# A change to a kernel

A Trainium2 kernel in raw Bass. Each change is traced through the code before it is run; then its result is given, and at the end why.

## The inputs

From the reference program:

~~~python
D_MODEL = 1024
BATCH = 1
SEQ = 256
DEPTH = 1
DEC_BATCH = 8
DEC_SEQ = 1
PAST_LEN = 2048
PAGE_SIZE = 128
HEAD_DIM = 64
ATT_HEADS = 8
ATT_W = ATT_HEADS * HEAD_DIM
MEM_HEADS = 4
MEM_W = MEM_HEADS * HEAD_DIM
CONV_W = D_MODEL // 4
MIX_W = ATT_W + CONV_W + MEM_W
PROJ_W = 3 * ATT_W + MEM_W + 3 * CONV_W
N_MEM = 256
CONV_K = 3
MOBA_BLOCK = 256
MOBA_TOPK = 3
Q_BLOCK = 128
N_EXPERTS = 32
TOP_K = 4
D_FF = D_MODEL
SWIGLU_LIMIT = 7.0
SWIGLU_ALPHA = 1.702
EXPERT_BLOCK = 128
LN_EPS = 1e-5
DN_ALPHA = (2 * DEPTH) ** 0.25
DN_BETA = (8 * DEPTH) ** -0.25
kernel_name = 'moba_shortconv_memxattn_moe_step'
~~~

The reference program's inputs, by name, type and shape:

~~~text
x_prompt: float32 [1, 256, 1024]
x_sample: float32 [8, 1, 1024]
cache_k: float32 [1, 160, 128, 8, 64]
cache_v: float32 [1, 160, 128, 8, 64]
cache_mem_k: float32 [1, 8, 256, 4, 64]
cache_mem_v: float32 [1, 8, 256, 4, 64]
state_conv: float32 [1, 8, 2, 256]
page_table: int32 [8, 16]
mem_prompt: float32 [1, 256, 1024]
w_in: float32 [1, 1024, 2560]
w_mem_kv: float32 [1, 1024, 512]
w_conv: float32 [1, 3, 256]
g_mix: float32 [1, 1024]
w_out: float32 [1, 1024, 1024]
ln1_g: float32 [1, 1024]
ln1_b: float32 [1, 1024]
w_router: float32 [1, 1024, 32]
b_router: float32 [1, 32]
w_gate_up: float32 [1, 32, 1024, 2048]
b_gate_up: float32 [1, 32, 2048]
w_down: float32 [1, 32, 1024, 1024]
b_down: float32 [1, 32, 1024]
ln2_g: float32 [1, 1024]
ln2_b: float32 [1, 1024]
~~~

## The kernel

This version passes the check below. Parts that the changes do not touch are left out, as marked.

~~~python
from contextlib import ExitStack
import concourse.bass as bass
from concourse import mybir
ALU = mybir.AluOpType
ACT = mybir.ActivationFunctionType
AX = mybir.AxisListType
F32 = mybir.dt.float32
BF16 = mybir.dt.bfloat16
I32 = mybir.dt.int32
U32 = mybir.dt.uint32
BIG = 1.0e30
PARTS = 128
# ... lines 13 to 19 left out
def layer_kernel(nc, x_prompt, x_sample, cache_k, cache_v, cache_mem_k, cache_mem_v, state_conv, page_table,
# ... lines 21 to 24 left out
    D = x_prompt.shape[2]
    NP = x_prompt.shape[1]
    NS = x_sample.shape[0]
    T = NP + NS
    KC = D // PARTS
    HD = 64
    HEADS = cache_k.shape[3]
    MHEADS = cache_mem_k.shape[3]
    AW = HEADS * HD
    MW = MHEADS * HD
    NMEM = mem_prompt.shape[1]
    PAGES = page_table.shape[1]
# ... lines 37 to 41 left out
    E = w_router.shape[2]
    FF = w_down.shape[2]
    TOPK = 4
# ... lines 45 to 47 left out
    MAX_BLOCKS = E + (T * TOPK) // (SLOTS + 1)
    ENTRIES = MAX_BLOCKS + 2
    STEPS = 1 + T // SLOTS
    HALF = D // 2
    QUARTER = D // 4
    DK = FF // (2 * PARTS)
    STAGED = 3
# ... lines 55 to 65 left out
    with ctx:
# ... lines 67 to 71 left out
        gate_up_w = sb("gate_up_w", [PARTS, KC, 2 * FF])
        down_w = sb("down_w", [PARTS, KC, D])
        RA = sb("pages_a", [PARTS, PAGES * AW])
        RB = sb("pages_b", [PARTS, PAGES * AW + AW])
        ring = [RA, RB[:, 0:PAGES * AW]]
        x_rows = sb("x_rows", [PARTS, 3, D])
        x_cols = sb("x_cols", [PARTS, KC, T])
        work = sb("work", [PARTS, 2 * KC * NMEM + 32])
# ... lines 80 to 90 left out
        bank = [ctx.enter_context(nc.psum_tensor(f"bank{i}", [PARTS, 512], F32))[:, :] for i in range(8)]
        used = {"c": 0, "s": 0}
        def const(n, rows=PARTS):
# ... lines 94 to 97 left out
        def scratch(n, rows=PARTS):
# ... lines 99 to 141 left out
        o_cols = x_cols
        bias_left = gate_up_w[0:3 * E, 3, :]
# ... lines 144 to 152 stand in the diff
            rb["n"] += n
            assert rb["n"] <= PAGES * AW + AW
            return RB[0:rows, a:a + n]
        xg = part_b(HALF)
        xg_t = part_b(HALF).rearrange("p (j h s) -> p j h s", j=4, h=2)
        gate_v, up_v, sig_v, hid = part_b(QUARTER), part_b(QUARTER), part_b(QUARTER), part_b(QUARTER)
        hid_t = part_b(2 * PARTS).rearrange("p (r g s) -> p r g s", r=2, g=GROUPS)
        quad_rows = part_b(D)
        slot_hot = part_b(3 * PAIR).rearrange("p (c s) -> p c s", c=3)
        slot_weight_t, last_weight_t = part_b(T), part_b(T)
# ... lines 163 to 174 stand in the diff
        weight_parts = pick_room.rearrange("p (t k) -> p t k", k=TOPK)
        weight_hot = pick_room[:, 0:3 * TOPK * E].rearrange("p (c k e) -> p c k e", c=3, k=TOPK)
# ... lines 177 to 186 stand in the diff
        final = ((bank[6], bank[7]), (bank[0], bank[4]), (bank[2], bank[3]))
        down_tiles = down_flat.rearrange("p (k n) -> p k n", k=DK)
        down_part = work[:, 4 * AW:5 * AW]
        down_rows = down_flat.rearrange("p (k r n) -> p k r n", k=DK, r=2)
        ident = const(PARTS)
# ... lines 192 to 243 left out
        w4 = scratch(3 * TOPK).rearrange("p (c k) -> p c k", c=3)
        w4s = scratch(3)
# ... lines 246 to 252 left out
        slot4 = scratch(3 * TOPK).rearrange("p (c k) -> p c k", c=3)
# ... lines 254 to 265 left out
        block_iota = small[0:1, at_blocks:at_blocks + ENTRIES]
# ... lines 267 to 270 left out
        router_in, ln2_in, bias_in = sem("router_in"), sem("ln2_in"), sem("bias_in")
        down_bias_in = sem("down_bias_in")
        sum_ready, sum_added = sem("token_columns_ready"), sem("token_columns_added")
        sums_zeroed, moe_ready, pieces_ready = sem("sums_zeroed"), sem("moe_rows_ready"), sem("bias_pieces")
        left_ready, weight_ready = sem("bias_left"), sem("slot_weights")
        weights_picked, rows_numbered = sem("slot_weights_picked"), sem("block_rows_numbered")
        tokens_spread, spread_kept = sem("token_slots_spread"), sem("token_slots_kept")
        tokens_ready = sem("token_slots_and_weights")
        mem_scored, mem_kv_in, page_rows_ready = sem("mem_keys_scored"), sem("mem_kv_in"), sem("page_rows_ready")
        consts_made, const_ready = sem("constants_made"), sem("const_ready")
# ... lines 281 to 290 left out
        x1_ready, x1t_ready, x1t_copied = sem("x1_ready"), sem("x1_turned"), sem("x1_turned_copied")
        lg_ready, so_ready, own_ready = sem("router_logits"), sem("own_spread"), sem("own_score")
# ... lines 293 to 296 left out
        unit_read, mm_ready, mm_max, mm_exp = sem("values_read"), sem("mem_rows"), sem("mem_max"), sem("mem_exp")
        mm_norm, mmt_ready, mmt_copied = sem("mem_norm"), sem("mem_turned"), sem("mem_turned_copied")
        mpv_done, mom_ready, xm_ready = sem("mem_values"), sem("mem_masked"), sem("router_shift")
        xe_ready, ch_ready, cnt_ready = sem("router_exp"), sem("chosen_ready"), sem("counts_ready")
        rp_ready, rg_ready, rg_copied = sem("ranges_spread"), sem("ranges_turned"), sem("ranges_copied")
        table_ready, parts_ready = sem("block_table"), sem("sample_parts")
# ... lines 303 to 314 left out
        rows_split = sem("token_rows_split")
# ... lines 316 to 322 left out
        gu_in = [sem(f"gate_up_in{k}") for k in range(KC)]
        stage_in, STAGE_IN = (w_q_in, w_k_in, w_v_in)[0:STAGED], 16
        dn_in = [sem(f"down_in{k}") for k in range(DK)]
        dve_n, pool_n = Counter(sem("dve_step")), Counter(sem("pool_step"))
# ... lines 327 to 364 left out
        def _(sp):
            sp.dma_start(x_rows[:, 0:2, :], x_prompt[0].rearrange("(c p) d -> p c d", p=PARTS)).then_inc(x_in, 16)
            sp.dma_start(x_rows[0:NS, 2, :], x_sample[:, 0, :]).then_inc(x_in, 16)
# ... lines 368 to 381 left out
            sp.dma_start(ln1_gain, ln1_g[0][None, :].broadcast_to([PARTS, D])).then_inc(ln1_in, 16)
            sp.dma_start(ln1_bias, ln1_b[0][None, :].broadcast_to([PARTS, D])).then_inc(ln1_in, 16)
# ... lines 384 to 394 left out
            for r in range(3):
                sp.dma_start(bias_left[r * E:(r + 1) * E, 0:2 * FF], b_gate_up[0]).then_inc(bias_in, 16)
            gu_k = w_gate_up[0].rearrange("e (k p) n -> e p k n", p=PARTS)
            dn_k = w_down[0].rearrange("e (k p r) n -> e p k (r n)", p=PARTS, r=2)
# ... lines 399 to 405 stand in the diff
                for k in tiles_k:
                    sp.dma_start(gate_up_w[:, k, :], gu_k[0, :, k, :]).then_inc(gu_in[k], 16)
# ... lines 408 to 413 left out
            sp.wait_ge(unit_read, 2 * NS)
            sp.wait_ge(pv_done, NS)
            load_down(*range(at_scores // (2 * D), DK))
            sp.wait_ge(oc_copied, 2)
            sp.wait_ge(conv_stored, 16 * 2)
# ... lines 419 to 424 stand in the diff
            def load_expert(e, first):
                last = sp.value_load(last_block[0:1, bass.ds(e - 1, 1)], min_val=0, max_val=MAX_BLOCKS - 1)
                for k in range(first, KC):
                    sp.wait_ge(gu_used, last * KC + (k + 1))
                    sp.dma_start(gate_up_w[:, k, :],
                                 gu_k[bass.ds(e, 1), :, k, :].rearrange("a p n -> (a p) n")).then_inc(gu_in[k], 16)
                for k in range(DK):
                    sp.wait_ge(dn_used, last * DK + (k + 1))
# ... lines 433 to 442 stand in the diff
            sp.wait_ge(gu_used, last_no * KC + 4)
            sp.dma_start(bias_down, b_down[0]).then_inc(down_bias_in, 16)
            for c in range(2):
                sp.wait_ge(y_ready, c + 1)
                sp.dma_start(y_prompt[0, c * PARTS:(c + 1) * PARTS, :], x_rows[:, c, :]).then_inc(out_done, 16)
            sp.wait_ge(y_ready, 3)
            sp.dma_start(y_sample[:, 0, :], x_rows[0:NS, 2, :]).then_inc(out_done, 16)
# ... lines 450 to 453 left out
        def _(pe):
# ... lines 455 to 459 left out
            def spread(b):
                if b == 1:
                    pe.wait_ge(page_rows_ready, 1)
                if b >= 2:
                    pe.wait_ge(front_scored, b - 1)
                    pe.wait_ge(query_kept, b - 1)
                pe.matmul(bank[6 + b % 2][:, :], row_pick(b), q_new, start=True, stop=True).then_inc(qb_ready, 1)
            def row_pick(b):
                return ident[0:NS, b:b + 1].broadcast_to([NS, PARTS])
            pe.wait_ge(consts_made, IDENT_MADE)
            pe.wait_ge(consts_made, PAGE_HOT_MADE)
            pe.wait_ge(page_f_ready, 1)
            pe.matmul(bank[7][:, 0:NS], page_hot, page_nos, start=True, stop=True).then_inc(page_spread, 1)
            for i, (kind, n) in enumerate(tiles):
# ... lines 474 to 515 left out
                else:
                    copied(("mkv", 3))
                    for j in range(4):
                        src = mem_cols[:, j, n * PARTS:(n + 1) * PARTS] if kind == "mr" else \
# ... lines 520 to 525 left out
            def hold_clock(n, out, cols=512):
                for _ in range(n):
                    pe.matmul(out[:, 0:cols], ident, ident.unsqueeze(1).broadcast_to([PARTS, cols // PARTS, PARTS]),
                              start=True, stop=True)
            def unit_scores(i):
# ... lines 531 to 535 left out
                for c, (a, z) in enumerate(spans(mem)):
# ... lines 537 to 539 left out
                    if not mem:
                        if i == MHEADS:
                            pe.wait_ge(consts_made, EYES_MADE)
# ... lines 543 to 575 left out
            unit_scores(0)
            for i in range(NU + 2):
# ... lines 578 to 584 stand in the diff
                if i == 9:
                    turn_scores()
# ... lines 587 to 605 left out
            def square_sums():
# ... lines 607 to 609 left out
                for first, n, out in sections:
                    for j in range(n):
# ... lines 612 to 619 stand in the diff
                last = pe.transpose(bank[2 + g // 8][:, (g % 8) * ROWS:(g % 8 + 1) * ROWS],
                                    logits[:, g * PARTS:(g + 1) * PARTS], ident[0:ROWS, 0:ROWS])
            last.then_inc(ptt_ready, 1)
            pe.matmul(bank[5][0:NS, 320:320 + ROWS], po_spread, ident[0:ROWS, 0:ROWS], start=True, stop=True)\
# ... lines 624 to 633 left out
            def turn_x1(c):
                rows = PARTS if c < 2 else NS
                pe.wait_ge(x1_ready, c + 1)
# ... lines 637 to 643 left out
            def prompt_logits():
# ... lines 645 to 656 left out
                last.then_inc(lg_ready, 1)
# ... lines 658 to 685 left out
            for b in range(NS):
# ... lines 687 to 690 left out
                for g in range(PAGES):
                    if g % (PAGES // 2) == 0:
                        if g:
                            last.then_inc(unit_read, 1)
# ... lines 695 to 698 left out
                last.then_inc(unit_read, 1)
# ... lines 700 to 739 left out
            for half in range(2):
                for j in (0, 2, 4, 6, 1, 3, 5, 7):
                    grp = j // 2
                    last = pe.matmul(bank[half][32 * grp:32 * grp + 32, :], o_cols[:, j, T - 32:T],
                                     w_o[:, j, half * HALF:(half + 1) * HALF], start=(j % 2 == 0), stop=(j % 2 == 1))
                last.then_inc(parts_ready, 1)
            for half in range(2):
# ... lines 747 to 752 stand in the diff
            for k in range(KC):
                last = pe.matmul(bank[4][0:NS, 2 * E:3 * E], o_cols[:, k, NP:T], w_r[:, k, :],
                                 start=(k == 0), stop=(k == KC - 1))
            last.then_inc(lg_ready, 1)
# ... lines 757 to 764 left out
            pe.matmul(ranks[0:NS, 2 * E:3 * E], ones_b[:, 0:NS], c1, start=False, stop=False)
            pe.matmul(ranks[0:NS, 2 * E:3 * E], tri_b[0:NS, 0:NS], c2, start=False, stop=True)
# ... lines 767 to 780 stand in the diff
                    rows = PARTS if c < 2 else NS
                    for half in range(2):
                        last = pe.matmul(p_gather[half * PAIR:(half + 1) * PAIR, :], slot_hot[0:rows, c, :],
                                         x_rows[0:rows, c, half * HALF:(half + 1) * HALF], start=(c == 0), stop=(c == 2))
# ... lines 785 to 791 stand in the diff
                            pe.matmul(p_gather[half * PAIR:(half + 1) * PAIR, :], slot_hot_b[:, c, :],
                                      x_pieces[c][piece][:, half * HALF:(half + 1) * HALF],
                                      start=(c == 0 and piece == 0), stop=False)
# ... lines 795 to 810 left out
            def gate_up_tile(e, side, k):
                pe.wait_ge(gu_in[k], e * 16 + 16)
                for g in range(GROUPS):
                    last = pe.matmul(p_gu[side][g * SLOTS:(g + 1) * SLOTS, :],
                                     xg_t[:, k % 4, k // 4, side * SLOTS:(side + 1) * SLOTS],
# ... lines 816 to 835 stand in the diff
                    last = pe.transpose(p_hid_t[:, r * PARTS:(r + 1) * PARTS],
# ... lines 837 to 843 stand in the diff
                    last = pe.matmul(bank[5][PAIR:PAIR + E, c * PARTS:c * PARTS + rows], expert_weight[0:rows, c, :],
                                     ident[0:rows, 0:rows], start=True, stop=True)
                last.then_inc(tokens_spread, 1)
# ... lines 847 to 858 left out
            def add_quad(quad, d):
                pe.wait_ge(weight_ready, quad + 1)
                for u in range(KC):
# ... lines 862 to 864 left out
                    pe.matmul(bank[5 + u % 3][:, 0:T], quad_rows[:, u * PARTS:(u + 1) * PARTS], slot_weight_t,
                              start=True, stop=True).then_inc(sum_ready, 1)
            gather_first()
# ... lines 868 to 873 stand in the diff
            pe.wait_ge(table_ready, 1)
# ... lines 875 to 881 stand in the diff
                q = group * 2 + j
                i, d = group * 4 + (2 * j + 2 - side), group * 4 + (2 * j + 1 - side)
                with pe.If(i < count):
# ... lines 885 to 937 left out
            pe.wait_ge(spread_kept, 1 + 2 * TOPK)
# ... lines 939 to 946 left out
        def _(act):
# ... lines 948 to 952 left out
            for i, (kind, n) in enumerate(tiles):
                src = bank[i % 4]
                act.wait_ge(tile_ready, i + 1)
                scale = 1.0
                if kind == "small":
                    dst, src = ((g_cols, src[:, 0:KC]), (w_cols, src[:, 0:6].rearrange("p (j i) -> p j i", j=2)),
                                (s_cols, src[:, 0:32].rearrange("p (j b r) -> p j b r", j=2, b=NS)))[n]
                elif kind == "xt":
                    dst, src = x_cols[:, n, :], src[:, 0:T]
                elif kind == "proj":
                    dst, src = p_cols[:, n, :], src[:, 0:T]
                    if n < CK or CM <= n < CB:
                        scale = QSCALE
                elif kind == "mt":
                    dst, src = mem_x[:, n, :], src[:, 0:NMEM]
                elif kind == "mkv":
                    dst, src = mem_cols[:, n, :], src[:, 0:NMEM]
                elif kind in ("qs", "ks", "vs"):
                    dst, src = {"qs": q_new, "ks": k_new, "vs": v_new}[kind], src[0:NS, :]
                elif kind == "qms":
                    dst, src = qm_new, src[0:NS, 0:MW]
                else:
                    dst = {"kr": k_rows, "vr": v_rows, "mr": mkv_rows}[kind][:, n, :]
                act.activation(dst, src, ACT.Copy, scale=scale).then_inc(tile_copied, 1)
                for b in SPREAD_AFTER.get((kind, n), ()):
                    if b < KEPT:
# ... lines 979 to 981 left out
                        act.activation(q_wide[b % 4], bank[6 + b % 2][:, :], ACT.Copy).then_inc(query_kept, 1)
# ... lines 983 to 991 left out
            for i in range(NU + 2):
# ... lines 993 to 1005 left out
                if 1 <= i <= NU:
# ... lines 1007 to 1013 left out
                    act.activation(probs_t[:, n % 2, 0:wide], bank[2][:, 0:wide], ACT.Copy).then_inc(pt_copied, 1)
                if 2 <= i:
# ... lines 1016 to 1019 left out
                    act.activation(o_cols[p:p + HD, (OMEM if mem else OATT) + h // 2, 0:NP],
                                   bank[4][p:p + HD, (n % 2) * NP:(n % 2 + 1) * NP], ACT.Copy).then_inc(o_copied, 1)
# ... lines 1022 to 1029 left out
            act.activation(conv_rows, bank[4][0:CONV_ROWS, 0:2 * PARTS], ACT.Copy).then_inc(conv_kept, 1)
# ... lines 1031 to 1041 left out
            act.activation(po_new, bank[5][0:NS, 320:320 + ROWS], ACT.Copy).then_inc(po_copied, 1)
# ... lines 1043 to 1048 left out
            def bias_piece(i):
# ... lines 1050 to 1052 left out
                act.activation(bias_up[0:rows], bias_left[0:rows], ACT.Copy).then_inc(pieces_ready, 1)
# ... lines 1054 to 1066 left out
            def x1_columns(c):
                for i in range(2):
                    act.wait_ge(x1t_ready, 2 * c + i + 1)
                    act.activation(o_cols[:, 4 * i:4 * i + 4, c * PARTS:(c + 1) * PARTS],
                                   bank[2 + i][:, :].rearrange("p (k t) -> p k t", k=4), ACT.Copy).then_inc(x1t_copied, 1)
# ... lines 1072 to 1074 left out
            act.activation(logit_parts, bank[0][:, 0:NP], ACT.Copy).then_inc(lgt_copied, 1)
            act.wait_ge(oc_ready, 2)
            act.activation(o_cols[:, OATT:OATT + 4, NP:T], bank[5][:, 320:320 + 4 * NS].rearrange("p (j b) -> p j b", j=4),
                           ACT.Copy).then_inc(oc_copied, 1)
            act.activation(o_cols[:, OMEM:OMEM + 2, NP:T], bank[5][:, 256:256 + 2 * NS].rearrange("p (j b) -> p j b", j=2),
                           ACT.Copy).then_inc(oc_copied, 1)
# ... lines 1081 to 1084 left out
            for half in range(2):
                act.wait_ge(parts_ready, half + 1)
                act.wait_ge(inverse_ready, 1)
                act.activation(sample_parts[:, half, :], bank[half][:, :], ACT.Copy, scale=rms_s).then_inc(parts_copied, 1)
            layernorm_root(3, NS, 2)
            for i in range(2):
                act.wait_ge(x1t_ready, 5 + i)
                act.activation(o_cols[:, 4 * i:4 * i + 4, NP:T],
                               bank[2 + i][:, :].rearrange("p (k t) -> p k t", k=4)[:, :, 0:NS], ACT.Copy)\
# ... lines 1094 to 1101 stand in the diff
            def copy_turned(n, side):
                act.wait_ge(xgt_ready, n)
                if side == 1 and not isinstance(n, int):
                    act.wait_ge(gu_used, (2 * n - 2) * KC)
# ... lines 1106 to 1116 stand in the diff
            def keep_down_part(n):
                act.wait_ge(dn_used, n * DK + DK)
                for h in range(2):
                    act.activation(down_part[h * PAIR:h * PAIR + SLOTS, :], bank[1][h * PAIR + SLOTS:(h + 1) * PAIR, :], ACT.Copy)\
# ... lines 1121 to 1126 left out
            copy_turned(1, 1)
            act.wait_ge(table_ready, 1)
# ... lines 1129 to 1135 stand in the diff
                j, side = BLOCK_ORDER[at]
                q = group * 2 + j
                i, d = group * 4 + (2 * j + 2 - side), group * 4 + (2 * j + 1 - side)
                with act.If(i < count):
# ... lines 1140 to 1156 left out
            act.activation(last_rows[0:PAIR, 0:HALF], bank[1][0:PAIR, :], ACT.Copy).then_inc(final_low_copied, 1)
# ... lines 1158 to 1166 left out
        def _(pool):
            def step(instruction):
                pool.wait_ge(pool_n.sem, pool_n.on(instruction))
            def iota(dst, pattern, base=0, cm=0):
                return pool.iota(dst, pattern, base=base, channel_multiplier=cm, allow_small_or_imprecise_dtypes=True)
            step(pool.memset(ident, 0.0))
            pool.affine_select(ident, ident, [[-1, PARTS]], ALU.not_equal, 1.0, base=0, channel_multiplier=1)\
                .then_inc(consts_made, 1)
            pool.iota(rowi[:, 0:1], [[1, 1]], base=0, channel_multiplier=1).then_inc(consts_made, 1)
            step(pool.memset(page_hot, 1.0))
            spread = PARTS // PAGES
            step(pool.affine_select(page_hot, page_hot, [[1, PARTS]], ALU.is_ge, 0.0, base=0, channel_multiplier=-spread))
            pool.affine_select(page_hot, page_hot, [[-1, PARTS]], ALU.is_ge, 0.0, base=spread - 1, channel_multiplier=spread)\
                .then_inc(consts_made, 1)
# ... lines 1181 to 1197 left out
            iota(slot_id, [[1, PAIR]]).then_inc(const_ready, 1)
# ... lines 1199 to 1216 left out
            def load_values(b, part):
# ... lines 1218 to 1221 left out
                else:
                    pool.wait_ge(unit_read, 2 * (b - 2) + part + 1)
# ... lines 1224 to 1239 left out
            last.then_inc(consts_made, 1)
# ... lines 1241 to 1268 left out
            iota(logits, [[1, PAGES], [PAGES, PARTS]], base=-PAST).then_inc(consts_made, 1)
# ... lines 1270 to 1288 left out
            pool.sem_inc(conv_done, 1)
            load_values(0, 1)
            def load_router():
                pool.wait_ge(mem_scored, 2)
                pool.dma_start(w_r, w_router[0].rearrange("(p k) e -> p k e", p=PARTS)).then_inc(router_in, 16)
                pool.dma_start(br_row, b_router[0][None, :].broadcast_to([PARTS, E])).then_inc(router_in, 16)
            for b in range(2, NS):
                if b == 4:
# ... lines 1297 to 1316 stand in the diff
            step(pool.memset(sums_room, 0.0))
            pool.sem_inc(sum_added, 8)
            with pool.Fori(2, E) as e:
                last = pool.value_load(last_block[0:1, bass.ds(e - 1, 1)], min_val=0, max_val=MAX_BLOCKS - 1)
# ... lines 1321 to 1327 stand in the diff
                dve.wait_ge(dve_n.sem, dve_n.on(instruction))
            dve.wait_ge(consts_made, ROWI_MADE)
# ... lines 1330 to 1373 left out
            def unit_visit(i):
                if 1 <= i <= NU:
# ... lines 1376 to 1379 left out
                    dve.reciprocal(row_inv[:, n % 2, :], row_sum[:, n % 2, :]).then_inc(inv_ready, 1)
# ... lines 1381 to 1389 left out
            def own_scores():
# ... lines 1391 to 1394 left out
                dve.tensor_tensor(so_spread.rearrange("p (b h) -> p b h", b=NS), delta8.rearrange("p (b h) -> p b h", b=NS),
                                  so.unsqueeze(1).broadcast_to([NS, NS, HEADS]), ALU.mult).then_inc(so_ready, 1)
# ... lines 1397 to 1462 left out
            dve.wait_ge(consts_made, POSITIONS_MADE)
# ... lines 1464 to 1468 left out
            def layernorm_center(c, banks, order):
# ... lines 1470 to 1477 left out
                dve.sem_inc(res_ready, 1)
# ... lines 1479 to 1481 left out
            def layernorm_scale(c, order):
# ... lines 1483 to 1486 left out
                dve.scalar_tensor_tensor(x, ln_gained[0:rows], s[:, 5:6], ln1_bias[0:rows], ALU.mult, ALU.add)\
                   .then_inc(x1_ready, 1)
# ... lines 1489 to 1535 left out
            def memory_softmax():
                dve.wait_ge(mm_ready, 1)
                dve.tensor_reduce(mstat[:, 0:1], bank[4][0:MROWS, 0:NMEM], AX.X, ALU.max, negate=True).then_inc(mm_max, 1)
# ... lines 1539 to 1541 left out
            def mask_memory():
                dve.wait_ge(mpv_done, 1)
                dve.tensor_tensor(mem_masked.rearrange("p q (h d) -> p (q h) d", h=MHEADS),
                                  bank[1][:, :].rearrange("p (q d) -> p q d", d=HD),
                                  hot4.rearrange("p q h -> p (q h)").unsqueeze(2).broadcast_to([PARTS, 2 * MHEADS, HD]),
                                  ALU.mult).then_inc(mom_ready, 1)
            def leave_bias(i):
# ... lines 1549 to 1554 stand in the diff
                step(dve.tensor_tensor(lg[:, 0:2, :], pl[:, 0:2, :], br_row.unsqueeze(1).broadcast_to([PARTS, 2, E]), ALU.add))
                dve.sem_inc(prompt_logits_read, 1)
# ... lines 1557 to 1579 left out
            leave_bias(2)
            layernorm_center(1, bank[0:2], 2)
# ... lines 1582 to 1587 stand in the diff
            dve.tensor_tensor(sq_s, o_cols[:, :, T - 32:T], o_cols[:, :, T - 32:T], ALU.mult).then_inc(sq_ready, 1)
            dve.wait_ge(sq_ready, 2)
            dve.tensor_tensor(o_cols[:, :, NP:T], o_cols[:, :, NP:T], g_cols.unsqueeze(2).broadcast_to([PARTS, KC, NS]),
                              ALU.mult).then_inc(mix_ready, 1)
            dve.wait_ge(rt_ready, 3)
            dve.reciprocal(rms_s, rms_s).then_inc(inverse_ready, 1)
            dve.wait_ge(pv_done, NS)
            dve.wait_ge(unit_read, 2 * NS)
            dve.memset(quad_rows, 0.0).then_inc(sums_zeroed, 1)
            layernorm_center(2, bank[6:8], 3)
            layernorm_scale(2, 3)
            dve.wait_ge(lg_ready, 2)
# ... lines 1600 to 1602 left out
            dve.tensor_tensor(w4, max8[:, :, 0:TOPK], max8[:, :, 0:1].broadcast_to([PARTS, 3, TOPK]), ALU.subtract)\
               .then_inc(xm_ready, 1)
            step(dve.tensor_tensor(onehot, iota32.unsqueeze(1).unsqueeze(1).broadcast_to([PARTS, 3, TOPK, E]),
# ... lines 1606 to 1611 stand in the diff
                                   thresholds.unsqueeze(1).broadcast_to([PARTS, E, STEPS]), ALU.is_gt))
            step(dve.tensor_reduce(nb, nb_cmp, AX.X, ALU.add))
            step(dve.tensor_tensor_scan(ends, ones[:, 0:E], nb, 0.0, ALU.mult, ALU.add))
            step(dve.tensor_tensor(starts, ends, nb, ALU.subtract))
            dve.sem_inc(rp_ready, 1)
# ... lines 1617 to 1621 left out
                                          ALU.mult, ALU.add))
            step(dve.tensor_tensor(oh_g, onehot, slots_g.unsqueeze(2).broadcast_to([PARTS, 3, TOPK, E]), ALU.mult))
# ... lines 1624 to 1629 stand in the diff
                    dve.wait_ge(step_b, n)
                dve.tensor_tensor(slot_eq, slot_id.unsqueeze(1).unsqueeze(3).broadcast_to([PARTS, 3, PAIR, TOPK]),
                                  slot4.unsqueeze(2).broadcast_to([PARTS, 3, PAIR, TOPK]), ALU.is_equal).then_inc(step_a, 1)
                dve.wait_ge(step_a, n + 1)
                dve.tensor_scalar(slot_id, slot_id, float(PAIR), None, ALU.add).then_inc(step_b, 1)
                if isinstance(n, int) and n == 0:
                    dve.tensor_reduce(slot_hot, slot_eq, AX.X, ALU.add).then_inc(hot_ready, 1)
                else:
                    with nc.allow_low_precision(reason="zeros and ones"):
                        dve.tensor_reduce(slot_hot_b, slot_eq, AX.X, ALU.add).then_inc(hot_ready, 1)
# ... lines 1640 to 1644 left out
            def number_rows():
                step(dve.tensor_scalar(last_slots, ends[:, E - 1:E], -1.0, float(SLOTS), ALU.add, ALU.mult))
                step(dve.tensor_tensor(row_past, last_slots, row_f[:, 7:8], ALU.add))
                dve.wait_ge(spread_kept, 2 * TOPK)
# ... lines 1649 to 1658 left out
            def final_weights():
# ... lines 1660 to 1662 left out
                dve.tensor_reduce(slot_weight_t, weight_parts, AX.X, ALU.add).then_inc(final_weight_ready, 1)
# ... lines 1664 to 1682 left out
            def hidden(n, side):
# ... lines 1684 to 1686 left out
                dve.tensor_scalar(up_v, gu[:, QUARTER:HALF], -LIMIT, LIMIT, ALU.max, ALU.min).then_inc(gu_read, 1)
# ... lines 1688 to 1695 left out
            dve.wait_ge(rg_copied, 1)
            dve.sem_inc(step_c, 1)
            bias_rows(0, 0)
            bi = ENTRIES
            dve.wait_ge(consts_made, BLOCK_NUMBERS_MADE)
# ... lines 1701 to 1706 left out
            step(dve.tensor_copy(last_block, block_ef[:, 0:E]))
            step(dve.tensor_copy(n_blocks[:, 0:1], ends[0:1, E - 1:E]))
# ... lines 1709 to 1722 stand in the diff
            dve.wait_ge(table_ready, 1)
# ... lines 1724 to 1729 stand in the diff
                q = group * 2 + j
                i = group * 4 + (2 * j + 2 - side)
                with dve.If(i < count):
# ... lines 1733 to 1751 left out
            dve.wait_ge(ln2_in, 32)
            dve.wait_ge(dn_used, last_no * DK + DK)
            dve.tensor_copy(last_rows[0:PAIR, HALF:D], bank[1][PAIR:PARTS, :]).then_inc(final_high_copied, 1)
            def center(c):
# ... lines 1756 to 1763 left out
                dve.sem_inc(fin_sq, 1)
            def gain(c):
                rows = PARTS if c < 2 else NS
                dve.scalar_tensor_tensor(gate_up_w[0:rows, c, D:2 * D], x_rows[0:rows, c, :], ln_s[0:rows, c, 2:3],
                                         ln2_gain[0:rows], ALU.add, ALU.mult).then_inc(gained, 1)
# ... lines 1769 to 1783 left out
def kernel(**inputs):
# ... lines 1785 to 1789 left out
    for name in _INS:
        a = np.ascontiguousarray(inputs[name])
        arrays[f"in_{name}"] = a
        args.append(nc.dram_tensor(f"in_{name}", a.shape, mybir.dt.from_np(a.dtype), kind="ExternalInput").ap())
# ... lines 1794 to 1797 left out
    for i, shape in enumerate(outs):
        args.append(nc.dram_tensor(f"out_{i}", shape, F32, kind="ExternalOutput").ap())
# ... lines 1800 to 1802 left out
~~~

## The check

Each version is built for the chip and then run in the instruction-level simulator with its race detector on. The run must end, and the outputs must be finite and agree with the reference within bounds. A version can fail by a data race, a semaphore race, a deadlock, NaN or inf, wrong values, a read of memory that it has not written, or a refusal by the build. The simulator fills memory that was never written with NaN and refuses most reads of bytes that still belong to an earlier tile. The race detector takes semaphore waits and drains, with what follows from them, as order. Queue order serves between TensorE's matmuls and transposes, except in the row-tile case below; on another engine it does not order a compute instruction's write after an earlier compute instruction's read, whatever the distance. It also counts as data races, when nothing orders them, two engines on one PSUM bank and 32-partition quadrant, reads included; two matmuls from different row tiles of one tiling mode into one bank and quadrant; and two Pool instructions in which different Q7 cores both read or both write the same 16 partitions, the cores being counted from each operand's start partition. A wait on an engine's compute instruction covers its earlier compute instructions. Most reads of SBUF or PSUM bytes last written under another tensor's name are refused, padding included.

## Change 1, to the kernel above

~~~diff
--- before.py
+++ after.py
@@ -144,9 +144,10 @@
         bias_up = work[0:3 * E, 0:FF].bitcast(BF16)
         last_rows = gate_up_w[:, 3, 0:D]
         bias_down = last_rows[PAIR:PAIR + E]
-        ln2_gain, ln2_bias = RA[:, 6 * D:7 * D], RA[:, 7 * D:8 * D]
-        staged = RA[:, 0:STAGED * 2 * FF].rearrange("p (k n) -> p k n", k=STAGED)
-        assert STAGED * 2 * FF <= 6 * D
+        ln2_gain, ln2_bias = work[:, D:2 * D], RA[:, 7 * D:8 * D]
+        wide_cols = x_cols.rearrange("p k t -> p (k t)")
+        staged = (RA[:, 3 * D:5 * D], RA[:, 5 * D:7 * D], wide_cols[:, 0:2 * FF])
+        assert 2 * FF == 2 * D and len(staged) == STAGED
         rb = {"n": 0}
         def part_b(n, rows=PARTS):
             a = rb["n"]
@@ -163,12 +164,12 @@
         expert_weight_t = last_weight_t[PAIR:PAIR + E]
         sums_room = part_b(KC * T)
         expert_sum = sums_room.rearrange("p (j t) -> p j t", j=KC)
-        x_left = sums_room[:, 0:D]
+        x_left = [RA[:, (3 + c) * D:(4 + c) * D] for c in range(3)]
         table_room = part_b(2 * TOPK * T)
         token_slots, token_weights = (table_room[:, a * TOPK * T:(a + 1) * TOPK * T].rearrange("p (t k) -> p t k", k=TOPK)
                                       for a in range(2))
-        assert ENTRIES * E <= 2 * TOPK * T
-        ends_cmp = table_room[0:1, 0:ENTRIES * E].rearrange("p (b e) -> p b e", e=E)
+        assert ENTRIES * E <= KC * T
+        ends_cmp = sums_room[0:1, 0:ENTRIES * E].rearrange("p (b e) -> p b e", e=E)
         oh_g = table_room[:, E * STEPS:E * STEPS + 3 * TOPK * E].rearrange("p (c k e) -> p c k e", c=3, k=TOPK)
         nb_cmp = table_room[:, 0:E * STEPS].rearrange("p (e m) -> p e m", m=STEPS)
         pick_room = work[:, 6 * AW:6 * AW + TOPK * T]
@@ -177,10 +178,8 @@
         slot_eq = pick_room[:, 0:3 * TOPK * PAIR].rearrange("p (c s k) -> p c s k", c=3, k=TOPK)
         onehot = work[:, 4 * AW:4 * AW + 3 * TOPK * E].rearrange("p (c k e) -> p c k e", c=3, k=TOPK)
         slot_hot_b = slot_hot.rearrange("p c s -> p (c s)")[:, 0:3 * PAIR // 2].bitcast(BF16).rearrange("p (c s) -> p c s", c=3)
-        wide_cols = x_cols.rearrange("p k t -> p (k t)")
-        x_pieces = [[wide_cols[:, 0:HALF], wide_cols[:, 2 * HALF:3 * HALF], work[:, D:D + HALF]],
-                    [wide_cols[:, HALF:2 * HALF], wide_cols[:, 3 * HALF:4 * HALF], work[:, D + HALF:2 * D]],
-                    [work[:, 5 * AW:5 * AW + HALF], sums_room[:, D:D + HALF], sums_room[:, D + HALF:2 * D]]]
+        x_pieces = [[RA[:, (3 * c + piece) * HALF:(3 * c + piece + 1) * HALF] for piece in range(3)] for c in range(2)]
+        x_pieces.append([work[:, 5 * AW:5 * AW + HALF], RA[:, 6 * D:6 * D + HALF], RA[:, 6 * D + HALF:7 * D]])
         x_pieces = [[piece.bitcast(BF16) for piece in chunk] for chunk in x_pieces]
         PACKED = 2 * 32 + NS
         sample_packed = x_pieces[2][0][0:PACKED]
@@ -399,7 +398,6 @@
             sp.wait_ge(unit_read, 2 * (NS - 1))
             for part in range(2):
                 sp.wait_ge(ring_in[(NS - 1) % 2][part], ring_total(NS - 1))
-            sp.dma_start(ln2_gain, ln2_g[0][None, :].broadcast_to([PARTS, D])).then_inc(ln2_in, 16)
             sp.dma_start(ln2_bias, ln2_b[0][None, :].broadcast_to([PARTS, D])).then_inc(ln2_in, 16)
             sp.wait_ge(pieces_ready, 3)
             def load_gate_up(*tiles_k):
@@ -419,6 +417,7 @@
             load_gate_up(2)
             sp.wait_ge(proj_ready, 3)
             load_gate_up(4, 5, 6, 7)
+            sp.dma_start(ln2_gain, ln2_g[0][None, :].broadcast_to([PARTS, D])).then_inc(ln2_in, 16)
             sp.wait_ge(x1_ready, 3)
             load_gate_up(0, 1)
             sp.wait_ge(table_ready, 1)
@@ -433,10 +432,11 @@
                     sp.dma_start(down_tiles[:, k, :],
                                  dn_k[bass.ds(e, 1), :, k, :].rearrange("a p n -> (a p) n")).then_inc(dn_in[k], 16)
             load_expert(1, 0)
+            sp.wait_ge(rows_split, 3)
             with sp.Fori(2, E) as e:
                 for k in range(STAGED):
                     sp.wait_ge(gu_in[k], e * 16)
-                    sp.dma_start(staged[:, k, :],
+                    sp.dma_start(staged[k],
                                  gu_k[bass.ds(e, 1), :, k, :].rearrange("a p n -> (a p) n")).then_inc(stage_in[k], 16)
                 load_expert(e, STAGED)
             last_no = sp.value_load(n_blocks[0:1, 1:2], min_val=E - 1, max_val=MAX_BLOCKS - 1)
@@ -578,7 +578,7 @@
                 if i + 1 < NU:
                     unit_scores(i + 1)
                 if i == 0:
-                    hold_clock(14, bank[5])
+                    hold_clock(18, bank[5])
                 if i == 2:
                     pe.wait_ge(so_ready, 1)
                     pe.matmul(bank[3][0:ROWS, 0:1], so_spread, ones[0:NS, 0:1], start=True, stop=True).then_inc(own_ready, 1)
@@ -612,8 +612,9 @@
                         last = pe.matmul(out, ones, squares[:, first + j, :], start=(j == 0), stop=(j == n - 1))
                 last.then_inc(ss_ready, 1)
             memory_queries(0)
+            hold_clock(2, bank[2])
             pe.wait_ge(sm_max, 1)
-            hold_clock(2, bank[7])
+            hold_clock(1, bank[7])
             square_sums()
             pe.wait_ge(sm_p, 1)
             for g in range(PAGES):
@@ -747,6 +748,7 @@
                 pe.wait_ge(parts_copied, half + 1)
                 last = pe.matmul(bank[6 + half][0:NS, :], sum_groups, sample_parts[:, half, :], start=True, stop=True)
             last.then_inc(proj_ready, 1)
+            hold_clock(4, bank[5])
             turn_x1(2)
             pe.wait_ge(x1t_copied, 6)
             pe.wait_ge(prompt_logits_read, 1)
@@ -767,14 +769,28 @@
             pe.matmul(counts, ones_b, c0, start=True, stop=False)
             pe.matmul(counts, ones_b, c1, start=False, stop=False)
             pe.matmul(counts, ones_b[0:NS, :], c2, start=False, stop=True).then_inc(cnt_ready, 1)
-            hold_clock(1, bank[5])
+            def spread(n, out, per_token):
+                for c in range(3):
+                    rows = PARTS if c < 2 else NS
+                    last = pe.matmul(out[:, c * PARTS:c * PARTS + rows],
+                                     per_token[0:rows, c, n:n + 1].broadcast_to([rows, PARTS]),
+                                     ident[0:rows, 0:rows], start=True, stop=True)
+                last.then_inc(tokens_spread, 1)
+            pe.wait_ge(tokens_ready, 1)
+            spread(0, bank[0], w4)
+            spread(1, bank[1], w4)
             pe.wait_ge(rp_ready, 1)
             for a, row in enumerate((starts, ends)):
                 for r in range(3):
                     last = pe.matmul(bank[7][r * E:(r + 1) * E, a:a + 1], row, ident[:, 0:1], start=True, stop=True)
             last.then_inc(rg_ready, 1)
             p_gu, p_down, p_gather, p_hid_t = (bank[0], bank[4]), bank[1], bank[2], bank[3]
-            hold_clock(3, bank[5])
+            spread(2, bank[3], w4)
+            spread(3, bank[4], w4)
+            pe.wait_ge(tokens_ready, 2)
+            pe.wait_ge(rg_copied, 1)
+            spread(0, bank[6], slot4)
+            spread(1, bank[7], slot4)
             def gather_first():
                 pe.wait_ge(hot_ready, 1)
                 for c in range(3):
@@ -785,7 +801,7 @@
                 last.then_inc(gat_ready, 1)
             def gather(n):
                 pe.wait_ge(hot_ready, n + 1)
-                pe.wait_ge(rows_split, 1)
+                pe.wait_ge(rows_split, 3)
                 for c in range(2):
                     for piece in range(3):
                         for half in range(2):
@@ -816,20 +832,6 @@
                                      gate_up_w[:, k, :].rearrange("p (s n) -> p s n", s=2)[:, :, g * QUARTER:(g + 1) * QUARTER],
                                      start=False, stop=(k == KC - 1))
                 last.then_inc(gu_used, 1)
-            def spread_tokens():
-                pe.wait_ge(tokens_ready, 1)
-                pe.wait_ge(sums_zeroed, 1)
-                for a, per_token in enumerate((slot4, w4)):
-                    for k in range(TOPK):
-                        n = TOPK * a + k
-                        if n >= 2:
-                            pe.wait_ge(spread_kept, n - 1)
-                        for c in range(3):
-                            rows = PARTS if c < 2 else NS
-                            last = pe.matmul(bank[6 + n % 2][:, c * PARTS:c * PARTS + rows],
-                                             per_token[0:rows, c, k:k + 1].broadcast_to([rows, PARTS]),
-                                             ident[0:rows, 0:rows], start=True, stop=True)
-                        last.then_inc(tokens_spread, 1)
             def turn_hidden(n):
                 pe.wait_ge(hd_ready, n + 1)
                 for r in range(2):
@@ -837,7 +839,7 @@
                                         hid.rearrange("p (c r) -> p r c", r=2)[:, r, :], ident[:, :])
                 last.then_inc(hdt_ready, 1)
             def turn_expert_weights():
-                pe.wait_ge(tokens_ready, 1)
+                pe.wait_ge(tokens_ready, 3)
                 pe.wait_ge(sums_zeroed, 1)
                 for c in range(3):
                     rows = PARTS if c < 2 else NS
@@ -868,6 +870,7 @@
             turn_gathered(0)
             pe.wait_ge(pieces_ready, 3)
             pe.wait_ge(xgt_copied, 1)
+            pe.wait_ge(spread_kept, TOPK)
             gate_up_bias(0, 0)
             for k in range(KC):
                 gate_up_tile(0, 0, k)
@@ -875,7 +878,9 @@
             count = pe.value_load(n_blocks[0:1, 0:1], min_val=E, max_val=MAX_BLOCKS)
             last_no = pe.value_load(n_blocks[0:1, 1:2], min_val=E - 1, max_val=MAX_BLOCKS - 1)
             sums_made = pe.value_load(n_blocks[0:1, 2:3], min_val=KC * ((E - 1) // 4), max_val=KC * (MAX_BLOCKS // 4))
-            spread_tokens()
+            for n in (2, 3):
+                pe.wait_ge(spread_kept, TOPK + n - 1)
+                spread(n, bank[4 + n], slot4)
             turn_expert_weights()
             def blocks_from(group, at):
                 j, side = BLOCK_ORDER[at]
@@ -1094,8 +1099,17 @@
                    .then_inc(x1t_copied, 1)
             act.wait_ge(xm_ready, 1)
             act.activation(w4, w4, ACT.Exp).then_inc(xe_ready, 1)
+            def keep_spread(count, src, token_room, n):
+                act.wait_ge(tokens_spread, count)
+                act.activation(token_room[:, :, n], src[:, 0:T], ACT.Copy).then_inc(spread_kept, 1)
+            keep_spread(1, bank[0], token_weights, 0)
+            keep_spread(2, bank[1], token_weights, 1)
             act.wait_ge(rg_ready, 1)
             act.activation(expert_range, bank[7][0:3 * E, 0:2], ACT.Copy).then_inc(rg_copied, 1)
+            keep_spread(3, bank[3], token_weights, 2)
+            keep_spread(4, bank[4], token_weights, 3)
+            keep_spread(5, bank[6], token_slots, 0)
+            keep_spread(6, bank[7], token_slots, 1)
             def copy_gathered(n):
                 act.wait_ge(gat_ready, n)
                 act.activation(xg, bank[2][:, :], ACT.Copy).then_inc(gat_copied, 1)
@@ -1106,11 +1120,6 @@
                 act.activation(xg_t.rearrange("p j h s -> p (j h) s")[:, :, side * SLOTS:(side + 1) * SLOTS],
                                bank[2][:, :].rearrange("p (j s) -> p j s", j=KC)[:, :, side * SLOTS:(side + 1) * SLOTS],
                                ACT.Copy).then_inc(xgt_copied, 1)
-            def keep_spread():
-                for n in range(2 * TOPK):
-                    act.wait_ge(tokens_spread, n + 1)
-                    act.activation((token_slots, token_weights)[n // TOPK][:, :, n % TOPK], bank[6 + n % 2][:, 0:T], ACT.Copy)\
-                       .then_inc(spread_kept, 1)
             def copy_hidden(n):
                 act.wait_ge(hdt_ready, n + 1)
                 act.activation(hid_t.rearrange("p r g s -> p (r g s)"), bank[3][:, 0:2 * PARTS], ACT.Copy).then_inc(hdt_copied, 1)
@@ -1129,7 +1138,8 @@
             count = act.value_load(n_blocks[0:1, 0:1], min_val=E, max_val=MAX_BLOCKS)
             last_no = act.value_load(n_blocks[0:1, 1:2], min_val=E - 1, max_val=MAX_BLOCKS - 1)
             sigmoid(0)
-            keep_spread()
+            keep_spread(7, bank[6], token_slots, 2)
+            keep_spread(8, bank[7], token_slots, 3)
             act.wait_ge(tokens_spread, 1 + 2 * TOPK)
             act.activation(expert_weight_t, bank[5][PAIR:PAIR + E, 0:T], ACT.Copy).then_inc(spread_kept, 1)
             def blocks_from(group, at):
@@ -1297,20 +1307,24 @@
                     load_router()
                 for part in range(2):
                     load_values(b, part)
-            pool.wait_ge(x1_ready, 3)
-            iota(block_iota, [[1, ENTRIES]]).then_inc(consts_made, 1)
-            pool.wait_ge(lg_ready, 2)
-            pool.wait_ge(table_ready, 1)
-            step(pool.memset(work[0:PACKED, 5 * AW:5 * AW + HALF], 0.0))
-            for c in range(3):
+            def split_rows(c):
                 rows = PARTS if c < 2 else NS
-                left = x_left[0:rows]
+                left = x_left[c][0:rows]
                 for piece in range(3):
                     whole = x_rows[0:rows, c, :] if piece == 0 else left
                     split = x_pieces[c][piece][0:rows]
                     step(pool.tensor_copy(split, whole))
                     if piece < 2:
                         step(pool.tensor_tensor(left, whole, split, ALU.subtract))
+            pool.wait_ge(unit_read, 2 * (NS - 1))
+            pool.wait_ge(x1_ready, 1)
+            split_rows(0)
+            pool.sem_inc(rows_split, 1)
+            pool.wait_ge(x1_ready, 3)
+            iota(block_iota, [[1, ENTRIES]]).then_inc(consts_made, 1)
+            pool.wait_ge(table_ready, 1)
+            step(pool.memset(work[0:PACKED, 5 * AW:5 * AW + HALF], 0.0))
+            split_rows(2)
             for piece in (1, 2):
                 step(pool.tensor_copy(sample_packed[32 * piece:32 * piece + NS, :], x_pieces[2][piece][0:NS]))
             pool.sem_inc(rows_split, 1)
@@ -1321,7 +1335,7 @@
                 for k in range(STAGED):
                     pool.wait_ge(stage_in[k], e * 16 + (STAGE_IN - 16))
                     pool.wait_ge(gu_used, last * KC + (k + 1))
-                    pool.tensor_copy(gate_up_w[:, k, :], staged[:, k, :]).then_inc(gu_in[k], 16)
+                    pool.tensor_copy(gate_up_w[:, k, :], staged[k]).then_inc(gu_in[k], 16)
         @block.vector
         def _(dve):
             def step(instruction):
@@ -1549,6 +1563,14 @@
                 dve.wait_ge(pieces_ready, i)
                 left = bias_left[0:(3 - i) * E]
                 dve.tensor_tensor(left, left, bias_up[0:(3 - i) * E], ALU.subtract).then_inc(left_ready, 1)
+            def split_rows(c):
+                dve.wait_ge(unit_read, 2 * (NS - 1))
+                for piece in range(3):
+                    whole = x_rows[:, c, :] if piece == 0 else x_left[c]
+                    step(dve.tensor_copy(x_pieces[c][piece], whole))
+                    if piece < 2:
+                        step(dve.tensor_tensor(x_left[c], whole, x_pieces[c][piece], ALU.subtract))
+                dve.sem_inc(rows_split, 1)
             def prompt_choice():
                 dve.wait_ge(router_in, 32)
                 dve.wait_ge(lg_ready, 1)
@@ -1582,6 +1604,7 @@
             mask_values(5)
             layernorm_scale(1, 2)
             mask_values(6)
+            split_rows(1)
             prompt_choice()
             mask_values(7)
             dve.wait_ge(oc_copied, 2)
@@ -1606,6 +1629,10 @@
                                    topf[:, :, 0:TOPK].unsqueeze(3).broadcast_to([PARTS, 3, TOPK, E]), ALU.is_equal))
             with nc.allow_low_precision(reason="zeros and ones"):
                 dve.tensor_reduce(chosen, onehot.rearrange("p c k e -> p c e k"), AX.X, ALU.add).then_inc(ch_ready, 1)
+            dve.wait_ge(xe_ready, 1)
+            step(dve.tensor_reduce(w4s, w4, AX.X, ALU.add))
+            step(dve.reciprocal(w4s, w4s))
+            dve.tensor_tensor(w4, w4, w4s.unsqueeze(2).broadcast_to([PARTS, 3, TOPK]), ALU.mult).then_inc(tokens_ready, 1)
             dve.wait_ge(cnt_ready, 1)
             cnt = bank[6][:, 3 * E:4 * E]
             step(dve.tensor_tensor(nb_cmp, cnt.unsqueeze(2).broadcast_to([PARTS, E, STEPS]),
@@ -1624,6 +1651,7 @@
             step(dve.tensor_reduce(slot4, oh_g, AX.X, ALU.add))
             for piece in (1, 2):
                 step(dve.tensor_copy(slot4[32 * piece:32 * piece + NS, 2, :], slot4[0:NS, 2, :]))
+            dve.sem_inc(tokens_ready, 1)
             def slots(n):
                 if not isinstance(n, int) or n > 0:
                     dve.wait_ge(gat_ready, n)
@@ -1709,14 +1737,10 @@
             step(dve.tensor_copy(n_blocks[:, 2:3], block_ef[:, E - 1:E]))
             step(dve.tensor_scalar(n_blocks[:, 2:3], n_blocks[:, 2:3], 2, 3, ALU.logical_shift_right, ALU.logical_shift_left))
             dve.tensor_copy(n_blocks[:, 1:2], block_ef[:, E - 1:E]).then_inc(table_ready, 1)
-            dve.wait_ge(xe_ready, 1)
-            step(dve.tensor_reduce(w4s, w4, AX.X, ALU.add))
-            step(dve.reciprocal(w4s, w4s))
-            step(dve.tensor_tensor(w4, w4, w4s.unsqueeze(2).broadcast_to([PARTS, 3, TOPK]), ALU.mult))
+            dve.wait_ge(tokens_ready, 1)
             step(dve.tensor_tensor(weight_hot, onehot, w4.unsqueeze(3).broadcast_to([PARTS, 3, TOPK, E]), ALU.mult))
             dve.tensor_reduce(expert_weight, weight_hot.rearrange("p c k e -> p c e k"), AX.X, ALU.add).then_inc(tokens_ready, 1)
             bias_rows(1, 1)
-            slots(1)
             dve.wait_ge(sums_zeroed, 1)
             dve.sem_inc(dn_copied, 2)
             dve.sem_inc(gu_read, 1)
@@ -1724,6 +1748,7 @@
             count = dve.value_load(n_blocks[0:1, 0:1], min_val=E, max_val=MAX_BLOCKS)
             last_no = dve.value_load(n_blocks[0:1, 1:2], min_val=E - 1, max_val=MAX_BLOCKS - 1)
             hidden(0, 0)
+            slots(1)
             number_rows()
             def blocks_from(group, at):
                 j, side = BLOCK_ORDER[at]
~~~

### Trace

1. Hunks in order.
- Aliases: `ln2_gain` to `work[:, D:2D]`; `staged` to RA 3D:5D, RA 5D:7D and `wide_cols[:, 0:2FF]`; `x_left` to RA 3D:6D; `ends_cmp` to `sums_room`; `x_pieces` to RA 0:3D, `work` and RA 6D:7D.
- SP: the gain load moves after `load_gate_up(4, 5, 6, 7)`; new `rows_split` wait of 3.
- PE: clock holds in banks 5, 2, 7 and 5; spreads move to banks 0, 1, 3, 4, 6, 7; `gather` waits for 3; waits on `spread_kept` and `tokens_ready` change.
- ACT: `keep_spread` is cut into eight calls.
- Pool: splits chunks 0 and 2. The `lg_ready` wait goes.
- DVE: splits chunk 1, normalises `w4` earlier, adds two `tokens_ready` increments, moves `slots(1)`.

2. Sizes. T = 264, KC = 8, D = FF = 1024, PAGES = 16, AW = 512. The quadrant code gives PAIR = 64 and SLOTS = 32. RA has 8192 = 8D columns. MAX_BLOCKS = 32 + 1056 // 33 = 64, ENTRIES = 66, and 66 * 32 = 2112 = KC * T, so the new assert holds exactly. `wide_cols` has 2112 columns, enough for 2048. No allocation grows.

3. Do the RA tenants collide? Chunk 0 pieces take 0:1536, chunk 1 pieces 1536:3072, leftovers 3072:6144, chunk 2 pieces 1 and 2 take 6144:7168, and the bias 7168:8192. All are disjoint. `staged[0]` and `staged[1]` cover 3072:7168, the leftovers and chunk 2's separate pieces. Later gathers use `x_pieces` for c in 0 and 1, and the samples through `sample_packed`, in `work`. The packing copies are stepped before Pool's final increment, and SP has `sp.wait_ge(rows_split, 3)` before the first staging DMA. That reuse is ordered.

4. Can `rows_split` reach 3 early? There is one increment after Pool chunk 0, one after DVE chunk 1, one after Pool chunk 2. Both waits need all three, so relative order does not matter. Each `sem_inc` follows stepped work.

5. Is RA free at the splits? Values for even b occupy RA; b = 6 is the last. Both split paths wait for `unit_read` 14, which PE gives after both parts of b = 6. b = 7 is in RB. Loads into RA ended before PE read them.

6. Does the DVE split read finished rows? `layernorm_scale(1, 2)` writes `x_rows[:, 1]` with `.then_inc(x1_ready, 1)`. Next come `mask_values(6)` and `split_rows(1)`, whose own wait is on PE's `unit_read`, not on `x1_ready` 2. The Trainium skill says a back-to-back DVE read after write is stale without a semaphore, and that one intervening DVE op removes it. `mask_values(6)` lies between, but its body and the position of `turn_x1(1)` are left out, so whether a wait there also covers the write is not printed. This remains a risk, not a shown fault. Inside the split every copy and subtraction is stepped, and the in-place subtraction uses equal addresses.

7. Pool chunk 0 waits for `x1_ready` 1, chunk 2 for `x1_ready` 3. The removed `lg_ready` wait guarded the old `x_cols` pieces. The memset at work 2560:3072 follows `table_ready`, which comes after DVE's `lg_ready` 2. All operands are SBUF, so Pool may use them. In `staged[2]`, `x_cols` was last read by the router matmuls; SP is past `table_ready`, which follows them.

8. `ends_cmp` in `sums_room`: DVE writes RB after its own `unit_read` 2 * NS wait. Pool zeroes the room after `table_ready`, hence after DVE's stepped use. No leftovers now live there.

9. Does an early token copy hit DVE's temporaries? `token_weights` is table columns 1056:2112. `nb_cmp` is 0:288 and `oh_g` is 288:672. Disjoint. `token_slots` is 0:1056, but PE spreads slots only after `tokens_ready` 2, issued after the stepped `slot4` reduction and copies. Moving `ends_cmp` out matters here, and it is done.

10. PSUM for the spreads.
- Banks 0 and 1: ACT read the sample parts, PE waited for `parts_copied`.
- Bank 3: `x1t_copied` 6 precedes.
- Bank 4: DVE's logit reads precede `tokens_ready` 1.
- Bank 6: the count at 3E:4E and the ranks are consumed before `tokens_ready` 2.
- Bank 7: PE waits for `rg_copied`.
- Before gate-up writes bank 0, PE waits for `spread_kept` 4, which covers banks 0, 1, 3, 4. Slot copies 5 and 6 free banks 6 and 7: n = 2 waits for 5, n = 3 for 6. Counts agree. The expert-weight spread is still the ninth.

11. Deadlock. ACT Exp gives `xe_ready`; DVE gives `tokens_ready` 1; PE does spreads 1 and 2; ACT copies them, then meets `rg_ready`, for which PE needs only `rp_ready` from DVE. PE then does spreads 3 and 4, and waits for `tokens_ready` 2, which needs earlier PE ranks only. DVE's `slots(1)` after `hidden(0, 0)` needs gate-up of block 0, which PE issues before the table loads, and `gat_ready` 1. ACT reaches `sigmoid(0)` before copies 7 and 8, and `number_rows` waits for 8 after that. No cycle appears.

12. `tokens_ready`: three DVE increments with stepped work between the first two; waits 1, 2, 3 are monotone. `w4` is written before the spreads and only read afterwards. The moved `slots(1)` writes `pick_room` after `hidden`, which itself waits on `g_ready`, an increment of a DVE instruction issued after the last read of `weight_hot`.

13. Redefined `spread` in the PE function: the old one serves the query spreads, issued earlier; printed later calls use the new three-argument form.

14. Clock holds. Bank 5 before `turn_x1(2)`: ACT's bank 5 copies precede its `parts_copied` increments, for which PE waited. Bank 2 after `memory_queries(0)`: the printed reader is ACT's `probs_t` copy. The PE wait covering it is left out, but value matmuls consume that copy. The later transposes overwrite bank 2 whole after `sm_p`.

15. `ln2_gain` in work 1024:2048: later tenants are `bias_up` 0:1024, `onehot` and `down_part` from 2048, the sample piece 2560:3072, and pick room from 3072; none overlap. Earlier tenants are in lines left out, and the DMA is issued before the `x1_ready` 3 wait. Nothing printed shows an overlap. DVE reads it behind `ln2_in` 32, which both loads must complete.

16. Weighing. The riskiest new accesses are the DVE read of `x_rows[:, 1]` without an `x1_ready` wait and the early gain DMA, where a data race would show first. The riskiest reuse that print can settle, staging over dead pieces, is closed by `sp.wait_ge(rows_split, 3)`. The printed lines show no definite fault, so the forecast is that the version passes.

Verdict before the run: it passes the check (chance of passing: 66 in 100).

### Result

The version failed with a data race.

~~~text
RaceCondition: Single-core race (core 0)
READ(x_rows) without proper synchronization with prior op WRITE(x_rows) which is DVE instruction #193, but this READ is only synchronized with DVE instructions through #192.
Prior Instruction I-3415 : DVE TensorScalarPtr wait:S[dve_step]>=83 out=[dt.float32@x_rows_set+1024:[[3072, 128], [1, 1024]]] in=[dt.float32@gate_up_w_set+1024:[[16384, 128], [1, 1024]], dt.float32@small_set+469:[[912, 128], [1, 1]], dt.float32@gate_up_w_set+3072:[[16384, 128], [1, 1024]]] op0=AluOpType.mult reverse0=False op1=AluOpType.add reverse1=False apply_transpose=False is_tensor_scalar_addr=False is_scalar_tensor_tensor=True is_tensor_tensor_scan=False negate_second_output=False  update:S[x1_ready]++1
Current Instruction I-3420 : DVE TensorCopy wait:S[values_read]>=14 out=[dt.bfloat16@pages_a_set+3072:[[16384, 128], [1, 1024]]] in=[dt.float32@x_rows_set+1024:[[3072, 128], [1, 1024]]]  update:S[dve_step]++1
~~~

## Trying a fix

Step 6 names the fault: the DVE TensorCopy (I-3420) reads chunk 1 of x_rows with only values_read 14 awaited, while the TensorScalarPtr (I-3415, DVE #193) signals x1_ready; order reaches #192 alone. `split_rows` must wait for x1_ready c + 1.

~~~diff
--- before.py
+++ after.py
@@ -1565,4 +1565,5 @@
                 dve.tensor_tensor(left, left, bias_up[0:(3 - i) * E], ALU.subtract).then_inc(left_ready, 1)
             def split_rows(c):
+                dve.wait_ge(x1_ready, c + 1)
                 dve.wait_ge(unit_read, 2 * (NS - 1))
                 for piece in range(3):
~~~

For c = 1 the new wait asks for x1_ready 2, which the layer-norm write of chunk 1 supplies, so the copy follows write #193. DVE has already issued that increment and the third comes later on DVE, so neither a deadlock nor a semaphore race should arise. The main risk is a second fault that this one hid, above all the early gain load into `work` or a clock hold on a bank whose readers are left out. Chance of passing: 77 in 100.

The patched version passed the check.

The run confirms that the added wait removes the race and that nothing hidden behind it fails the check; the patched version was not run on a chip. The patch cures the fault: count 2 comes from the write itself, and DVE has issued that write before the wait. No part of the change is given up. The early gain load and the clock holds, which the forecast named as risks, passed unaltered. The other printed splits, on Pool, already wait on `x1_ready`.

## Why change 1 failed

The rule that decides is the stated check's: waits and drains, with what follows from them, make order, and queue order serves between TensorE's matmuls and transposes, except in the row-tile case, but not between a write and a later read of the same bytes on DVE. A wait on `unit_read` speaks for PE's reads of the page values, not for the norm's write. Before the change Pool split all three chunks, behind `pool.wait_ge(x1_ready, 3)`; the move of chunk 1 to DVE left that wait behind.

On a chip: the Trainium skill (VectorE: DVE Perf Modes) says DRAIN does not make a same-engine read after write safe and measured stale reads of consecutive ops, but also that one intervening DVE op removes the staleness. `mask_values(6)` lies between, but its body is left out; with an op there, harm is unlikely. No run on a chip is shown.

The trace in hindsight. Step 6 found the exact pair and the missing wait, on "PE's `unit_read`, not on `x1_ready` 2". It then leaned on the chip observation about one intervening op, and left the order to unseen lines as "a risk, not a shown fault". The stated check takes waits and drains as order, so an intervening op without a wait is nothing to it. The printed code held a pointer: Pool's path has `pool.wait_ge(x1_ready, 1)` before `split_rows(0)`, while DVE's `split_rows` has only the `unit_read` wait. Step 16 named the same read among the riskiest and still forecast a pass. Its other named risk, the early gain DMA of step 15, stands in the patched version, which passed, so the check found no race there.

To carry over. When a change adds a DVE read of a buffer that an earlier DVE instruction wrote with only a `then_inc`, look for a DVE wait on that semaphore at that count or a higher one, for another wait that covers the write, such as one on a later DVE instruction, or for a drain between the two. Neither a wait that does not follow from the write nor ordinary DVE instructions in between, without such a wait or a drain, serve as that order for this checker.
